# A change to a kernel

A Trainium2 kernel in raw Bass. Each change is traced through the code before it is run; then its result is given, and at the end why.

## The inputs

From the reference program:

~~~python
D_MODEL = 1024
BATCH = 1
SEQ = 512
DEPTH = 1
CONV_DIM = D_MODEL
CONV_KERNEL = 31
SSM_EXPAND = 2
SSM_DIM = SSM_EXPAND * D_MODEL
SSM_HEAD_DIM = 64
SSM_HEADS = SSM_DIM // SSM_HEAD_DIM
SSM_GROUPS = 4
SSM_STATE = 128
SSM_CONV = 4
SSM_CHUNK = 128
SSM_BC = 2 * SSM_GROUPS * SSM_STATE
FFN_DIM = 2816
FFN_CONV = 3
DN_ALPHA = (2 * DEPTH) ** 0.25
DN_BETA = (8 * DEPTH) ** -0.25
LN_EPS = 1e-5
RMS_EPS = 1e-5
IN_SIZES = (2 * CONV_DIM, SSM_DIM, SSM_DIM + SSM_BC, SSM_HEADS, D_MODEL, D_MODEL)
IN_DIM = sum(IN_SIZES)
DEPTH_2 = 2
N_META = 16
MIX_WIDTH = D_MODEL
ATTN_WIDTH = MIX_WIDTH // 2
CONV_WIDTH = MIX_WIDTH - ATTN_WIDTH
HEAD_DIM = 64
N_Q_HEADS = ATTN_WIDTH // HEAD_DIM
N_KV_HEADS = 2
GROUP = N_Q_HEADS // N_KV_HEADS
KV_WIDTH = N_KV_HEADS * HEAD_DIM
CONV_GROUPS = 8
CONV_K = 3
WINDOW = 128
BLOCK = 128
LEAD_PAD = BLOCK - N_META
ROPE_THETA = 500000.0
ROT_DIM = HEAD_DIM // 4
D_FF = 4 * D_MODEL
IN_WIDTH = ATTN_WIDTH + 2 * KV_WIDTH + 3 * CONV_WIDTH
def setup_inputs(seed=0):
    out = dict(first_inputs(seed))
    for name, value in second_inputs(seed + 1).items():
        if name != "x":
            out[name + "_2"] = value
    return out
def setup_inputs(seed=0):
    import zlib
    import numpy as np
    out = dict(_drawn_inputs(seed))
    spreads = {}
    factors = {'conv_dw_b': 4.177,
     'conv_ln_g': 3.74,
     'conv_ln_b': 7.72,
     'ssm_conv_b': 6.191,
     'ssm_d': 6.994,
     'ssm_norm_w': 3.715,
     'ffn_dw_b': 6.411,
     'sinks_2': 8.0}
    for name, (base, spread) in spreads.items():
        noise = np.random.default_rng([zlib.crc32(name.encode()), seed]).standard_normal(out[name].shape)
        drawn = base * np.exp(spread * noise) if base else spread * noise
        out[name] = __import__('jax').numpy.asarray(drawn.astype(out[name].dtype))
    for name, factor in factors.items():
        out[name] = (out[name] * factor).astype(out[name].dtype)
    return out
~~~

## The kernel

This version passes the check below. Parts that the changes do not touch are left out, as marked.

~~~python
import math
from contextlib import ExitStack
import numpy as np
import concourse.bass as bass
from concourse import mybir
F32 = mybir.dt.float32
F32R = mybir.dt.float32r
ALU = mybir.AluOpType
ACT = mybir.ActivationFunctionType
AX_X = mybir.AxisListType.X
P = 128
D = 1024
KD = D // P
T = 512
# ... lines 15 to 18 left out
GH = HEADS // GROUPS
GP = GH // 2
XBC = SSM + 2 * GROUPS * STATE
XT, BT0, CT0, XBCT = SSM // P, SSM // P, SSM // P + GROUPS, XBC // P
TAPS = 31
TAPS_AT = [0, 4, 4, 9, 10, 14, 15, 19, 20, 20]
# ... lines 25 to 35 stand in the diff
LAYERS = 2
X_PARTS = 4
DT_AT = 6
META = 16
L = T + META
# ... lines 41 to 54 left out
        self.name, self.u0, self.z0, self.n, self.nm, self.nk = name, u0, first_tiles, n, nm, nk
# ... lines 56 to 74 left out
WORK, _ = make_plan(True)
# ... lines 76 to 86 left out
    at = 0
# ... lines 88 to 102 left out
def build(nc, xT, metaT, wstream, cols_d, heads_d, const1_d, const2_d, acs_d, outT):
    ctx = ExitStack()
    with ctx:
        sems = {}
        def sem(name):
            sems[name] = ctx.enter_context(nc.semaphore(name))
            return sems[name]
# ... lines 110 to 120 left out
        ahi = fixed("ahi", KD * L, F32R)
        alo = fixed("alo", KD * L, F32R)
        mu, std, rstd = (nc.alloc_sbuf_tensor_at(name, [P, L], F32, offset=top[0] + 4 * L * j)
# ... lines 124 to 126 left out
        def at(name, off, n, dt=F32, parts=P):
            assert R + off + 4 * n <= R_END, (name, R + off + 4 * n - R_END)
            return nc.alloc_sbuf_tensor_at(name, [parts, n], dt, offset=R + off)
        TB = 4 * T
# ... lines 131 to 150 left out
        VW = T + TAPS - 1
        v0 = ssd0 + 23 * TB
        vpad = at("vpad", v0, KD * VW)
        vo0 = v0 + 4 * KD * VW + (-4 * KD * VW) % 64
        vout = at("vout", vo0, KD * T)
        t0 = ssd0 + 16 * TB
        sumsq = [std, rstd, at("sumsq2", t0, T), at("sumsq3", t0 + TB, T)]
        rst = at("rst", t0, T)
# ... lines 159 to 165 stand in the diff
        sig = [mu, std]
        cbm = at("cbm", vo0 + 8 * TB, T)
        m_slot += [at(f"m_slot{s}", vo0 + (2 * s - 2) * TB, T) for s in (2, 3)]
# ... lines 169 to 173 left out
        mixlo = at("mixlo", v0, KD * T, F32R)
        res1 = at("res1", vo0, KD * T)
# ... lines 176 to 178 left out
        res2 = at("res2", (2 * FT + 4) * TB, KD * T)
# ... lines 180 to 216 left out
        PS = ctx.enter_context(nc.psum_tensor("PS", [P, 8 * 512], F32))
        def bank(b, n=512, off=0, parts=P):
            return PS[0:parts, b * 512 + off:b * 512 + off + n]
# ... lines 220 to 255 left out
        def col(name, k):
            a = COLS[name][0]
            if isinstance(k, int):
                return cols[:, a + k:a + k + 1]
            return cols[:, bass.ds(k + a, 1)]
        def cut(t, start, n):
            return t[:, start:start + n] if isinstance(start, int) else t[:, bass.ds(start, n)]
# ... lines 263 to 275 left out
        def norm_sems(name, what="pe act dve hi lo"):
            return {a: sem(f"{name}_{a}") for a in what.split()}
        def after(eng, counter, value):
            eng.wait_ge(counter.sem, value + counter.base)
        n_in, n_conv, n_1, n_2 = ({a: Counter(s) for a, s in norm_sems(name).items()}
# ... lines 281 to 289 left out
        sig_ok, v_ok = sem("sig_ok"), sem("glu_used")
        zs_ok, yg_ok, ysq_ok, ysq_sum = sem("zs_ok"), sem("yg_ok"), sem("ysq_ok"), sem("ysq_sum")
# ... lines 292 to 299 stand in the diff
                                                                      "ffn_hi", "ffn_lo"))
        STEPS = 2 * NB
# ... lines 302 to 307 left out
        norms = {"pre": dict(sq=KD, acc=KD, pe=1, std=1, hi=KD, lo=KD), "attn": dict(hi=4, lo=4),
                 "conv": dict(sq=4, acc=4, pe=1, std=1, dve=4, hi=4, lo=4),
                 "post": dict(sq=KD + 4, acc=KD + 4, pe=2, std=2, dve=2 * KD),
                 "mpre": dict(sq=KD, acc=KD, pe=1, std=1, hi=2 * KD, lo=2 * KD),
                 "mpost": dict(sq=KD + 2, acc=KD + 2, pe=2, std=2, dve=2 * KD)}
        layer_sems = {a: sem(a) for a in per_layer}
        norm_sem = {a: norm_sems(a, " ".join(steps)) for a, steps in norms.items()}
        def layer_counters(l):
# ... lines 316 to 319 left out
            for a, steps in norms.items():
                y["n_" + a] = {e: Counter(s, l * steps[e]) for e, s in norm_sem[a].items()}
            return y
        layers = [layer_counters(l) for l in range(LAYERS)]
        FIRST = KD // 2
        SHIFTED, REST, VAR, RECIP = KD, KD + 2, KD + 3, KD + 4
        def square_read(n, k):
            return (n is n_2) * (KD - 2) + max(k, 1)
        def centred(k, pe_odd):
            return k + 1 + (0 if pe_odd else max(k - 1, 0))
        def summed(pe_odd):
            return KD + (0 if pe_odd else KD)
        block = ctx.enter_context(nc.Block())
        def hold(eng, s, value, who):
            if isinstance(s, Counter):
                s, value = s.sem, value + s.base
            if isinstance(value, int):
                assert value >= 0
                if value > 0:
                    eng.wait_ge(s, value)
            else:
                eng.wait_ge(s, value)
                eng.sem_inc(turn[who])
        def units(stage, body, first=0, end=None):
# ... lines 344 to 373 left out
        def _(pool):
            def low(u):
                pool.wait_ge(hi_ready, u + 1)
                pool.wait_ge(lo_ready, u)
                nc.gpsimd.tensor_tensor(wlo[u % 2][:, :], raw[u % 2][:, :], whi[u % 2][:, :].bitcast(F32),
                                        ALU.subtract).then_inc(lo_ready, 1)
            with pool.Fori(0, GROUPS) as g:
                def gated(j):
                    hold(pool, y_ok, g * GP + (j + 1), "pool")
                    hold(pool, zs_ok, 2 * g + (j // 2 + 1), "pool")
                    t = cut(xbc, g * (GP * T) + j * T, T)
# ... lines 385 to 398 stand in the diff
                    after(pool, n["sq"], k + 1)
                    nc.gpsimd.drain()
# ... lines 401 to 406 stand in the diff
            def passes(out, w, blk, hi, lo, first, last):
                wh, wl = (t[:, blk * P:(blk + 1) * P] for t in w)
# ... lines 409 to 411 left out
                for o, h in zip(out, lo):
# ... lines 413 to 435 left out
            def linear(stage, hi, lo, width, parts=1, ready=None, together=0, hooks=None, amid=None,
# ... lines 437 to 439 left out
                def unit(i, s):
# ... lines 441 to 445 left out
                def early(units, ks):
# ... lines 447 to 480 left out
            def spin(turns, b=7):
                for _ in range(turns):
                    nc.tensor.matmul(bank(b, 128, 384), ident, ones, start=True, stop=True)
# ... lines 484 to 486 left out
            def shifted_sums(n, ready, src, sums):
# ... lines 488 to 490 left out
                chunk_sums(src[:, (KD - 1) * T:KD * T], False, True, 7).then_inc(n["pe"].sem, 1)
# ... lines 492 to 524 left out
            def spread(n, pe_odd=True):
                after(pe, n["dve"], summed(pe_odd) + 1)
                for c in range(CHUNKS):
                    row = ident[:, 32 * c:32 * c + 1].to_broadcast([P, P])
# ... lines 529 to 709 left out
            linear(WORK["ssm_out"], yn_hi, yn_lo, T, ready=lambda k: pe.wait_ge(ylo_ok, k + 1), behind=XT // 2)
# ... lines 711 to 720 left out
            for i in range(KD // 2):
                for t in range(2):
                    hold(pe, psum_free[0], (stage.u0 + 1) // 2 + 2 * i + (t - 1), "pe")
                    for s in range(2):
                        slot = stage.slot(s)
                        hold(pe, lo_ready, stage.u0 + 4 * i + (2 * t + s + 1), "pe")
                        for k in range(FT // 2):
# ... lines 728 to 730 left out
                            if (2 * i + t, s, k) == (FIRST, 0, FT // 4):
                                first_mean(n_2, r2_ok, 0)
                            mm = passes([bank(4 + 2 * t)], w2[slot], k, [fhi[:, kk * T:(kk + 1) * T]],
# ... lines 734 to 740 stand in the diff
                    down = WORK[f"down1_{l - 1}"]
                    first_units(stage, [wx[2], w2[stage.slot(1)]], y["n_pre"], every,
                                (2, lambda: sum_half(layers[l - 1]["n_mpost"], 1, KD + 2, down.slot(0) * 4 + 3, every)))
                    unscaled_rest(y["n_pre"], stage, every, 3)
                    after(pe, y["n_pre"]["std"], 1)
                else:
                    unscaled(y["n_pre"], stage, end=3)
# ... lines 748 to 891 left out
        def _(act):
# ... lines 893 to 895 left out
            def split_first(u):
                act.wait_ge(raw_in[u % 2], 16 * (u // 2 + 1))
                nc.scalar.activation(whi[u % 2][:, :], raw[u % 2][:, :], ACT.Copy).then_inc(hi_ready, 1)
            def split_next(stage, i, s):
# ... lines 900 to 905 left out
                nc.scalar.activation(whi[slot][:, :], raw[slot][:, :], ACT.Copy).then_inc(hi_ready, 1)
            def evacuate(stage, body, first=0, end=None):
                def unit(i, s):
                    split_next(stage, i, s)
                    body(i, s, stage.slot(s))
                units(stage, unit, first, end)
            def ln_squares(n, src, beside=None, pe_odd=True):
                for k in range(KD):
# ... lines 914 to 918 left out
                    nc.scalar.activation(sq1[k % 2][:, :], src[:, k * T:(k + 1) * T], ACT.Square).then_inc(n["act"].sem, 1)
# ... lines 920 to 923 left out
            def carried(n, dst, tiles=range(FIRST, KD)):
                for k in tiles:
                    c = slice(k * T, (k + 1) * T)
                    nc.scalar.activation(dst[:, c], alo[:, c].bitcast(F32), ACT.Copy, scale=ALPHA).then_inc(n["hi"].sem, 1)
            def shifted_square(n, src, k):
# ... lines 929 to 931 left out
                nc.scalar.activation(sq1[k % 2][:, :], src[:, k * T:(k + 1) * T], ACT.Square).then_inc(n["act"].sem, 1)
            def shifted_std(n):
                after(act, n["dve"], VAR)
                nc.scalar.activation(std[:, 0:P], std[:, 2 * P:3 * P], ACT.Sqrt, bias=col("eps5", 0)
                                     ).then_inc(n["act"].sem, 1)
            def shifted_copies(n):
                after(act, n["pe"], 4)
                nc.scalar.activation(mu[:, 0:T], bank(4), ACT.Copy).then_inc(n["act"].sem, 1)
                after(act, n["pe"], 5)
                nc.scalar.activation(rstd[:, 0:T], bank(5), ACT.Copy).then_inc(n["act"].sem, 1)
            def ln_out(n, src, g, b, func, dst, hi, tiles=range(KD), pe_odd=True, count=None):
                for k in tiles:
                    after(act, n["dve"], (summed(pe_odd) + 1 if count is None else count) + k + 1)
                    nc.scalar.activation(dst(k), src[:, k * T:(k + 1) * T], func, bias=col(b, k), scale=col(g, k))
                    if hi is not None:
                        drain()
                        nc.scalar.activation(hi[:, k * T:(k + 1) * T], dst(k), ACT.Copy).then_inc(n["hi"].sem, 1)
                    else:
                        drain()
                        fold(layers[0]["n_pre"], "mix_pre_0", k)
            def split_spare(j, u):
                act.wait_ge(raw_in[u % 2], 16 * (u // 2 + 1))
                nc.scalar.activation(wx[j][0][:, :], raw[u % 2][:, :], ACT.Copy).then_inc(hi_ready, 1)
            def split_unit(u, done):
                act.wait_ge(unit_done, done)
                act.wait_ge(raw_in[u % 2], 16 * (u // 2 + 1))
                nc.scalar.activation(whi[u % 2][:, :], raw[u % 2][:, :], ACT.Copy).then_inc(hi_ready, 1)
            def square_half(n, q, h, src, span):
                after(act, n["acc"], q - 1)
                nc.scalar.activation(span.cols(sq3[q % 2], h), src, ACT.Square).then_inc(n["sq"].sem, 1)
            def root_half(n, nk, h, b, span):
                after(act, n["pe"], h + 1)
                nc.scalar.activation(span.cols(std, h), bank(b, span.n // 2), ACT.Sqrt, bias=col("eps6", 0),
                                     scale=1.0 / (nk * P)).then_inc(n["std"].sem, 1)
# ... lines 966 to 969 left out
            def square(n, k, src, span=every):
# ... lines 971 to 973 left out
                nc.scalar.activation(dst if src.shape == dst.shape else split2(dst), src, ACT.Square).then_inc(n["sq"].sem, 1)
            def root(n, nk, b, span=every):
                after(act, n["pe"], 1)
                nc.scalar.activation(span.fit(std[:, 0:span.n]), span.psum(b), ACT.Sqrt, bias=col("eps6", 0),
                                     scale=1.0 / (nk * P)).then_inc(n["std"].sem, 1)
            def fold(n, g, k, span=every):
                t = span.of(hres, k)
                nc.scalar.activation(span.of(ahi, k), t, ACT.Copy, scale=col(g, k)).then_inc(n["hi"].sem, 1)
# ... lines 982 to 994 left out
            def dt_exponential():
# ... lines 996 to 999 left out
                nc.scalar.activation(dtt[2][:, :], dtt[1][:, :], ACT.Exp, scale=-1.0).then_inc(dt_exp, 1)
            stage = WORK["xbc"]
            def xbc_unit(i, s, slot):
                for m in range(2):
                    k = 4 * i + (2 * s + m)
                    nc.scalar.activation(cut(xbc, 2048 * i + (2 * s + m) * T, T), bank(2 * slot + m), ACT.Identity,
                                         bias=col("ssm_b", k), scale=col("ssm_w", 4 * k + 3)).then_inc(conv4_acc, 1)
# ... lines 1007 to 1020 left out
            nc.scalar.activation(tok[:, :], bank(4, 256), ACT.Copy).then_inc(dt_tok, 1)
# ... lines 1022 to 1030 left out
            def x_copy(g, j):
                nc.scalar.activation(x_slot[j % 2][:, :], cut(xbc, g * (GP * T) + j * T, T), ACT.Copy).then_inc(x_ok, 1)
            def group_start(g):
                nc.scalar.activation(b_slot[:, :], cut(xbc, g * T + BT0 * T, T), ACT.Copy).then_inc(b_ok, 1)
# ... lines 1035 to 1045 left out
            for g in range(GROUPS):
# ... lines 1047 to 1066 left out
                def head(q):
# ... lines 1068 to 1075 left out
                    for c in range(CHUNKS):
                        cs = slice(c * CHUNK, (c + 1) * CHUNK)
                        nc.scalar.activation(m_slot[q % 4][:, cs], acs_b[s][:, cs], ACT.Relu,
                                             bias=tok[:, bass.ds(g * GH + (c * 32 + q), 1)], scale=-1.0)
# ... lines 1080 to 1086 left out
                def bt_copy():
                    hold(act, bt_ps, g + 1, "act")
                    hold(act, st_ps, g, "act")
                    nc.scalar.activation(bt_sb[:, 0:384], bank(2, 384), ACT.Copy).then_inc(bt_ok, 1)
# ... lines 1091 to 1129 left out
            def y_high(tiles):
                for k in tiles:
                    act.wait_ge(y_normed, k + 1)
                    nc.scalar.activation(yn_hi[:, k * T:(k + 1) * T], xbc[:, k * T:(k + 1) * T], ACT.Copy
# ... lines 1134 to 1138 left out
            table(ACT.Sqrt)
            act.wait_ge(ss_ps, 1)
            nc.scalar.activation(rst[:, :], bank(4), ACT.Sqrt, bias=col("eps5", 0), scale=1.0 / (GP * P)
# ... lines 1142 to 1176 stand in the diff
            gate(stage, 1, ga)
            ln_squares(n_conv, vout, pe_odd=False)
            gate(stage, 2, ga)
# ... lines 1180 to 1182 left out
            ln_out(n_conv, *conv_out, range(0, 4), False)
            split_next(stage, 1, 1)
            ln_out(n_conv, *conv_out, range(4, KD), False)
            sigmoids(stage, 3, ga)
            def mix_unit(i, s, slot):
                for m in range(2):
                    hold(act, mix_ok, 4 * i + (2 * s + m + 1), "act")
                    c = 2048 * i + (2 * s + m) * T
                    nc.scalar.activation(cut(mixhi, c, T), cut(gb, c, T), ACT.Copy).then_inc(mixhi_ok, 1)
            evacuate(WORK["conv_out"], mix_unit)
            stage_w = WORK["w_o"]
            carried(n_1, res1)
            split_next(stage_w, 0, 0)
            split_next(stage_w, 0, 1)
            table(ACT.Sqrt)
            split_next(stage_w, 1, 0)
            for k in range(KD - 1):
                shifted_square(n_1, res1, k)
            split_next(stage_w, 1, 1)
            shifted_std(n_1)
            ln_out(n_1, res1, "ln1_g", "ln1_b", ACT.Identity, lambda k: res1[:, k * T:(k + 1) * T], ahi, count=RECIP)
            stage_u = WORK["ffn_up"]
            def up_unit(i, s, slot):
                for m in range(2):
                    k = 2 * i + (s + m * FT)
                    hold(act, flo_ok, 2 * i, "act")
                    nc.scalar.activation(fg[s][m][:, :], bank(2 * slot + m), ACT.Identity, bias=col("ffn_b", k),
                                         scale=col("ffn_w", 3 * k + 2)).then_inc(fa_ok, 1)
# ... lines 1211 to 1213 left out
                nc.scalar.activation(cut(fhi, 2 * T * i + s * T, T), fg[s][1][:, :], ACT.Copy).then_inc(fhi_ok, 1)
            evacuate(stage_u, up_unit)
            stage_d = WORK["ffn_down"]
# ... lines 1217 to 1219 left out
            last = stage_d.n - 1
            for u in range(last):
                split_next(stage_d, u // 2, u % 2)
                if u < KD - FIRST:
                    carried(n_2, res2, [FIRST + u])
                if u % 2 and u // 2 >= FIRST:
                    for k in range(KD)[0 if u // 2 == FIRST else u // 2:u // 2 + 1]:
                        shifted_square(n_2, res2, k)
            split_next(stage_d, last // 2, last % 2)
            shifted_std(n_2)
            act.wait_ge(meta_in, 16)
            hview = [hres[:, k * L + META:(k + 1) * L] for k in range(KD)]
            shifted_copies(n_2)
            ln_out(n_2, res2, "ln2_g", "ln2_b", ACT.Identity, lambda k: hview[k], None, count=RECIP)
            for l, y in enumerate(layers):
                after(act, y["pad_ok"], 1)
                act.dma_start(const2[:, :], const2_d).then_inc(const2_in, 16)
                stage = WORK[f"in_{l}"]
                near, far = stage.slot(1) * 4, stage.slot(0) * 4
                span, n0 = span_of(l), first_step(l)
                for u in range(3):
                    slot = stage.slot(u % 2)
                    if l and u == 1:
                        for k in range(KD):
                            square(y["n_pre"], k, every.of(hres, k))
# ... lines 1245 to 1275 left out
                def token_rms(b):
# ... lines 1277 to 1280 left out
                    nc.scalar.activation(small[:, 48 + b:49 + b], small[:, 48 + b:49 + b], ACT.Sqrt, bias=col("eps6", 0),
                                         scale=1.0 / 512).then_inc(y["astd_ok"].sem, 1)
                def turned_y(b):
                    after(act, y["yt_ps"], b - n0 // 2 + 1)
                    t0_, skip = max(b * WIN - LEAD, 0), LEAD if b == 0 else 0
                    for j in range(4):
                        o = nc.scalar.activation(ya[:, j * L + t0_:j * L + t0_ + WIN - skip],
                                                 bank(far if b == NB - 1 else far + 3, WIN - skip, j * P + skip), ACT.Copy,
                                                 scale=col(f"attn_g_{l}", j))
# ... lines 1290 to 1333 left out
                def out_half(u, h, m):
# ... lines 1335 to 1340 left out
                    src = bank(split_banks(stage, span, u) + 2 * m + h, span.n // 2)
# ... lines 1342 to 1371 left out
                W = span.n
                for h in range(2):
# ... lines 1374 to 1386 left out
                    def first_relus(s):
                        act.wait_ge(unit_done, stage.u0 + s + 1)
                        for m in range(2):
                            rows = rl[2 * s + m][:, 0:W]
# ... lines 1391 to 1452 left out
        def _(dve):
            drain = nc.vector.drain
            v = nc.vector
            def low(s, n, after_pool=None):
                hold(dve, hi_ready, n + 1, "dve")
                if after_pool is not None:
                    dve.wait_ge(lo_ready, after_pool)
                v.tensor_tensor(wlo[s][:, :], raw[s][:, :], whi[s][:, :].bitcast(F32), ALU.subtract
                                ).then_inc(lo_ready, 1)
            def low_at(u, after_pool=False):
                low(u % 2, u, u if after_pool else None)
            def low_next(stage, i, s):
                low(stage.slot(s), 2 * i + (stage.u0 + s + 2))
            def tap(acc, ps, w, sh, n=T):
                return v.scalar_tensor_tensor(acc[:, sh:n], ps[:, 0:n - sh], w, acc[:, sh:n], ALU.mult, ALU.add)
            def layer_norm(n, src, hi, lo, each=None, pe_odd=True, units=(), late=None, rows=None):
                after(dve, n["pe"], 1)
                for k in range(KD + 1):
                    if k < KD:
                        t = src[:, k * T:(k + 1) * T]
                        v.scalar_tensor_tensor(t, bank(4), -1.0 / D, t, ALU.mult, ALU.add).then_inc(n["dve"].sem, 1)
# ... lines 1474 to 1476 left out
                    elif k > 1 and not pe_odd:
                        after(dve, n["act"], k)
                        drain()
                        v.tensor_tensor(acc1[:, :], acc1[:, :], sq1[(k - 1) % 2][:, :], ALU.add).then_inc(n["dve"].sem, 1)
# ... lines 1481 to 1483 left out
                v.reciprocal(rstd[:, 0:P], std[:, 0:P]).then_inc(n["dve"].sem, 1)
                if rows is None:
                    after(dve, n["pe"], KD + 2 if pe_odd else 3)
                    rows = bank(5)
                else:
                    after(dve, n["act"], KD + 2)
                def act_low(k):
# ... lines 1491 to 1494 left out
                    v.tensor_tensor(lo[:, c], src[:, c], hi[:, c].bitcast(F32), ALU.subtract).then_inc(n["lo"].sem, 1)
                for k in range(KD):
                    t = src[:, k * T:(k + 1) * T]
                    v.tensor_tensor(t, t, rows, ALU.mult).then_inc(n["dve"].sem, 1)
# ... lines 1499 to 1513 left out
            def shifts(n, src, b):
                after(dve, n["pe"], 1)
                drain()
                for k in (FIRST, FIRST + 1, *range(FIRST), *range(FIRST + 2, KD)):
                    o = shift(n, src, k, b)
# ... lines 1519 to 1521 left out
            def square_sum(n, k, sums):
                after(dve, n["act"], k + 1)
                drain()
                v.tensor_tensor(sums[:, :], sq1[0][:, :] if k == 1 else sums[:, :], sq1[k % 2][:, :], ALU.add
                                ).then_inc(square_sums, 1)
            def shifted_sum(src, k, done):
# ... lines 1528 to 1534 stand in the diff
                after(dve, n["pe"], 2)
                v.tensor_scalar(mu[:, 0:P], bank(7, P), 1.0 / D, None, ALU.mult).then_inc(n["dve"].sem, 1)
                drain()
                v.scalar_tensor_tensor(std[:, P:2 * P], mu[:, 0:P], 1.0 / D, bank(7, P), ALU.mult, ALU.mult)
                drain()
                after(dve, n["pe"], 3)
                v.scalar_tensor_tensor(std[:, 2 * P:3 * P], bank(6, P), 1.0 / D, std[:, P:2 * P], ALU.mult, ALU.subtract
# ... lines 1542 to 1560 stand in the diff
                    v.tensor_tensor(lo[:, c], src[:, c], ahi[:, c].bitcast(F32), ALU.subtract).then_inc(n["lo"].sem, 1)
# ... lines 1562 to 1572 stand in the diff
                        act_low(k - 1)
                if each is None:
                    act_low(KD - 1)
            def add_up(tile, done):
                drain()
                v.tensor_tensor(acc1[:, :], acc1[:, :], tile, ALU.add).then_inc(done, 1)
            def lows(n, k, src, first, span=every):
                after(dve, n["hi"], k + 1)
                v.tensor_tensor(span.of(alo, first + k), src, span.of(ahi, first + k).bitcast(F32), ALU.subtract
                                ).then_inc(n["lo"].sem, 1)
            def add_square(n, k, span=every):
# ... lines 1584 to 1586 left out
                if k == 0:
                    v.tensor_copy(a, q).then_inc(n["acc"].sem, 1)
                else:
                    v.tensor_tensor(a, a, q, ALU.add).then_inc(n["acc"].sem, 1)
# ... lines 1591 to 1594 left out
            def add_square_half(n, q, h, span):
# ... lines 1596 to 1598 left out
                v.tensor_tensor(a, a, span.cols(sq3[q % 2], h), ALU.add).then_inc(n["acc"].sem, 1)
            def residual_half(n, g, span, h, hn, hg, beside):
# ... lines 1601 to 1603 left out
                def low_half(k):
                    if hn is not None:
                        after(dve, hn["hi"], h * KD + k + 1)
                        v.scalar_tensor_tensor(span.half(alo, k, h), span.half(hres, k, h), col(hg, k),
                                               span.half(ahi, k, h).bitcast(F32), ALU.mult, ALU.subtract
                                               ).then_inc(hn["lo"].sem, 1)
                for k in range(KD):
# ... lines 1611 to 1613 left out
                    v.tensor_tensor(r, r, t, ALU.add).then_inc(n["dve"].sem, 1)
# ... lines 1615 to 1619 left out
            def fold(n, g, k, span):
                after(dve, n["hi"], k + 1)
                v.scalar_tensor_tensor(span.of(alo, k), span.of(hres, k), col(g, k), span.of(ahi, k).bitcast(F32),
                                       ALU.mult, ALU.subtract).then_inc(n["lo"].sem, 1)
# ... lines 1624 to 1627 left out
            def residual(n, g, span, each):
                row_scale(n, span)
                for k in range(KD):
# ... lines 1631 to 1633 left out
                    v.tensor_tensor(h, h, t, ALU.add).then_inc(n["dve"].sem, 1)
                    each(k)
            def folding(n, g, span=every):
                def each(k):
                    if k:
                        fold(n, g, k - 1, span)
                    if k == KD - 1:
                        fold(n, g, k, span)
                return each
# ... lines 1643 to 1650 left out
            def long_taps(tiles, a, b, start=None):
                for w in range(a, b) if start is None else [start + k for k in range(a, b)]:
                    drain()
                    for u in tiles:
                        src, acc = cut(vpad, u * VW + w, T), cut(vout, u * T, T)
                        wc = col("conv_w", u * TAPS + w)
                        if isinstance(w, int) and w == 0:
                            v.tensor_scalar(acc, src, wc, col("conv_b", u), ALU.mult, ALU.add)
                        else:
                            v.scalar_tensor_tensor(acc, src, wc, acc, ALU.mult, ALU.add)
# ... lines 1661 to 1700 left out
            def dt_sums():
# ... lines 1702 to 1705 left out
                v.scalar_tensor_tensor(dt_[:, :], q_[:, :], 2.0, x_[:, :], ALU.mult, ALU.add).then_inc(dt_ready, 1)
# ... lines 1707 to 1721 left out
            v.scalar_tensor_tensor(ends[:, 0:128], tok[:, 0:128], -1.0, bank(5, 128), ALU.mult, ALU.add
                                   ).then_inc(end_in, 1)
            units(stage, xbc_unit, DT_AT + 2)
            dve.wait_ge(ends_ok, 1)
# ... lines 1726 to 1732 stand in the diff
                    t = cut(xbc, g * (GP * T) + j * T, T)
                    e = c_slot[j % 2][:, CHUNK:T]
                    v.tensor_tensor(e, bank(2 + j % 2, T - CHUNK, CHUNK), e, ALU.mult)
                    v.scalar_tensor_tensor(t, t, col("ssm_d", g * GP + j), bank(j % 2), ALU.mult, ALU.add)
                    drain()
                    t = cut(xbc, g * (GP * T) + (j * T + CHUNK), T - CHUNK)
                    v.tensor_tensor(t, t, e, ALU.add).then_inc(y_ok, 1)
# ... lines 1740 to 1798 left out
            def gated_sums(tiles):
                for k in tiles:
                    acc = sumsq[k // GP][:, 0:T]
# ... lines 1802 to 1834 left out
            def y_low(k):
# ... lines 1836 to 1839 left out
                v.tensor_tensor(yn_lo[:, c], xbc[:, c], yn_hi[:, c].bitcast(F32), ALU.subtract).then_inc(ylo_ok, 1)
# ... lines 1841 to 1856 left out
            for i in range(0, KD // 2):
                for s in range(2):
                    w0, w1 = (n + 1) // 2 * s, n if s else (n + 1) // 2
                    low_next(stage_s, i, s)
                    long_taps(late_tiles, w0, w0 + 2, n * i + TAPS_GATE)
                    hold(dve, ring_ok, 2 * i + (s + 1), "dve")
                    t = cut(gb, 2 * T * i + s * T, T)
                    v.tensor_tensor(t, t, ring[s][:, :], ALU.mult).then_inc(ring_used, 1)
                    long_taps(late_tiles, w0 + 2, w1, n * i + TAPS_GATE)
                    w = LAST_TAPS[2] + 2 * (2 * i + s)
                    long_taps([KD - 1], w, min(w + 2, TAPS))
            stage_a = WORK["gate_a"]
            drain()
# ... lines 1870 to 1878 stand in the diff
            def mix_unit(i, s):
                slot = stage_c.slot(s)
                g = stage_c.u0 + s + 1
                for m in range(2):
# ... lines 1883 to 1891 left out
                    v.tensor_tensor(cut(gb, c, T), cut(gb, c, T), cut(ga, c, T), ALU.add).then_inc(mix_ok, 1)
# ... lines 1893 to 1900 left out
            def w_o_tile(k):
# ... lines 1902 to 1912 left out
                if m == 0 and k >= FIRST:
                    o.then_inc(n_1["dve"].sem, 1)
                elif m == 1:
                    o.then_inc(psum_free[stage_w.slot(u % 2)], 1)
                    if k >= FIRST:
                        drain().then_inc(n_1["dve"].sem, 1)
# ... lines 1919 to 1942 left out
            def up_unit(i, s):
# ... lines 1944 to 1948 left out
                for m in range(2):
# ... lines 1950 to 1953 left out
                    tap(fg[s][m], bank(2 * slot + m), col("ffn_w", 3 * k), 2).then_inc(
# ... lines 1955 to 1965 left out
            stage_d = WORK["ffn_down"]
            v.memset(acc1[:, :], 0.0)
            def down_tile(k):
# ... lines 1969 to 1974 left out
                dve.wait_ge(unit_done, 2 * k + stage_d.u0 + 2)
# ... lines 1976 to 1978 left out
                else:
                    v.tensor_tensor(res2[:, c], res2[:, c], bank(4 + 2 * t), ALU.add).then_inc(n_2["dve"].sem, 1)
                    drain().then_inc(psum_free[0], 1)
                drain().then_inc(psum_free[1], 1)
                if k < FIRST:
                    v.scalar_tensor_tensor(res2[:, c], alo[:, c].bitcast(F32), ALPHA, res2[:, c], ALU.mult, ALU.add)
                    add_up(res2[:, c], r2_ok)
                if k < KD - 1:
                    low(stage_d.slot(1), 2 * k + stage_d.u0 + 3)
                if FIRST < k < KD - 1:
                    shifted_sum(res2, k, r2_ok)
                if k == FIRST:
                    for q in (1, 2, 3, 4):
                        square_sum(n_2, q, sums_2)
                elif FIRST < k < KD - 1:
# ... lines 1994 to 2000 stand in the diff
                v.memset(vch[:, 0:WIN + LEAD], 0.0)
                v.memset(vtok[:, 0:P], 0.0)
# ... lines 2003 to 2020 left out
                def rope(j):
# ... lines 2022 to 2028 left out
                    v.tensor_tensor(dst, rot[:, 0:L], rot[:, L:2 * L], ALU.add).then_inc(y["rope_ok"].sem, 1)
# ... lines 2030 to 2038 left out
                def conv(j):
                    acc, up_ = yconv[:, j * L:(j + 1) * L], upad[j % 2]
# ... lines 2041 to 2047 left out
                def b_gate(j):
# ... lines 2049 to 2053 left out
                    acc = split2(yconv[:, j * L:(j + 1) * L])
                    drain()
                    v.tensor_tensor(acc, acc, wide(near + 2 * m), ALU.mult).then_inc(y["yc_ok"].sem, 1)
# ... lines 2057 to 2060 left out
                v.tensor_tensor(vt, vt, rstd[:, :], ALU.mult).then_inc(y["vch_ok"].sem, 1)
# ... lines 2062 to 2181 left out
                W = span.n
                for h in range(2):
                    stage = WORK[f"up{h}_{l}"]
                    rl_ok, f_ok, f2hi_ok, f2lo_ok = (y[f"{a}{h}"] for a in ("rl_ok", "f_ok", "f2hi_ok", "f2lo_ok"))
                    def up_body(i, s):
# ... lines 2187 to 2194 left out
                        for m in range(2):
                            c = 4 * W * i + (2 * s + m) * W
                            hold(dve, f2hi_ok, 4 * i + (2 * s + m + 1), "dve")
                            v.tensor_tensor(cut(f2lo, c, W), rl[2 * s + m][:, 0:W], cut(f2hi, c, W).bitcast(F32),
                                            ALU.subtract).then_inc(f2lo_ok.sem, 1)
# ... lines 2200 to 2206 left out
                for u in range(KD - 2):
# ... lines 2208 to 2210 left out
                    v.tensor_tensor(t, t, span.tile(slot, 0), ALU.add).then_inc(psum_free[slot], 1)
# ... lines 2212 to 2264 left out
    def pairs(stage, b, order=None):
# ... lines 2266 to 2308 left out
        "conv_b": _tiles(i["conv_dw_b"][0]), "conv_ln_g": _tiles(i["conv_ln_g"][0]),
        "conv_ln_b": _tiles(i["conv_ln_b"][0]), "ssm_w": taps(i["ssm_conv_w"][0]), "ssm_b": _tiles(i["ssm_conv_b"][0]),
        "ssm_d": _tiles(np.repeat(i["ssm_d"][0], HEAD_P)), "ssm_norm": _tiles(i["ssm_norm_w"][0]),
        "ln1_g": _tiles(i["ln1_g"][0]), "ln1_b": _tiles(i["ln1_b"][0]), "ffn_w": taps(i["ffn_dw_w"][0]),
# ... lines 2313 to 2375 left out
~~~

## The check

Each version is built for the chip and then run in the instruction-level simulator with its race detector on. The run must end, and the outputs must be finite and agree with the reference within bounds. A version can fail by a data race, a semaphore race, a deadlock, NaN or inf, wrong values, a read of memory that it has not written, or a refusal by the build. The simulator fills memory that was never written with NaN and refuses most reads of bytes that still belong to an earlier tile.

## Change 1, to the kernel above

~~~diff
--- before.py
+++ after.py
@@ -25,11 +25,7 @@
 LAST_TAPS = [9, 13, 16]
 LOWS_AT = (3, 10)
 TAPS_GATE = 3
-POOL_TILE = KD - 2
 FIRST_TAPS = 3
-POOL_TAPS = 3
-POOL_TURNS = KD
-POOL_ENDS = 1 + POOL_TURNS * POOL_TAPS
 FFN = 2816
 FT = FFN // P
 ALPHA = 2.0 ** 0.25
@@ -159,7 +155,6 @@
         ring = [at(f"ring{s}", t0 + s * TB, T) for s in range(2)]
         ysq = [at(f"ysq{s}", t0 + (4 + s) * TB, T) for s in range(2)]
         ysq4 = [at(f"ysq4{s}", ssd0 + b * TB, T) for s, b in enumerate((4, 5, 6, 11))]
-        prod = ysq + [at("prod2", v0, T)]
         sq1 = ysq
         acc1 = at("acc1", t0 + 6 * TB, T)
         sums_1, sums_2 = at("sums_1", t0, T), at("sums_2", t0 + 7 * TB, T)
@@ -292,8 +287,7 @@
         ss_ps, ss_std, ss_rec, ss_bc = sem("ss_ps"), sem("ss_std"), sem("ss_rec"), sem("ss_bc")
         y_normed, yhi_ok, ylo_ok = sem("y_normed"), sem("yhi_ok"), sem("ylo_ok")
         xin_ok, vout_ok = sem("xin_ok"), sem("vout_ok")
-        prod_ok, prod_used, vout_first, ring_ok, ring_used = (sem(a) for a in (
-            "tap_prod", "tap_used", "tap_first", "ring_ok", "ring_used"))
+        ring_ok, ring_used = sem("ring_ok"), sem("ring_used")
         mix_ok, mixhi_ok, mixlo_ok = sem("mix_ok"), sem("mixhi_ok"), sem("mixlo_ok")
         r1_ok, r2_ok, square_sums = sem("r1_ok"), sem("r2_ok"), sem("square_sums")
         fa_ok, ft_ok, fs_ok, ff_ok, fhi_ok, flo_ok = (sem(a) for a in ("ffn_acc", "ffn_tap0", "ffn_silu", "ffn_prod",
@@ -385,14 +379,6 @@
                     nc.gpsimd.tensor_tensor(t, t, zs[j][:, :], ALU.mult).then_inc(yg_ok, 1)
                 for j in range(GP):
                     gated(j)
-            pool.wait_ge(vout_first, 1)
-            with pool.Fori(0, POOL_TURNS // 2) as i:
-                for s in range(2):
-                    for w in range(POOL_TAPS):
-                        acc = vout[:, POOL_TILE * T:(POOL_TILE + 1) * T]
-                        hold(pool, prod_ok, 2 * POOL_TAPS * i + (POOL_TAPS * s + w + 1), "pool")
-                        nc.gpsimd.drain()
-                        nc.gpsimd.tensor_tensor(acc, acc, prod[w][:, :], ALU.add).then_inc(prod_used, 1)
             def add_squares(n, span):
                 a = acc2[:, 0:span.n]
                 for k in range(1, KD):
@@ -401,6 +387,7 @@
                     nc.gpsimd.tensor_tensor(a, sq3[0][:, 0:span.n] if k == 1 else a, sq3[k % 2][:, 0:span.n], ALU.add
                                             ).then_inc(n["acc"].sem, 2 if k == 1 else 1)
             low(WORK["ffn_up"].u0 + 1)
+            low(WORK["in_0"].u0 + 1)
             add_squares(layers[0]["n_pre"], every)
         @block.tensor
         def _(pe):
@@ -734,7 +721,7 @@
                                         [flo[:, kk * T:(kk + 1) * T]], kk == 0, kk == FT - 1)
                         mm.then_inc(unit_done, 1)
             shifted_rows(n_2, r2_ok, res2, sums_2)
-            spin(16, 6)
+            spin(11, 6)
             for l, y in enumerate(layers):
                 stage = WORK[f"in_{l}"]
                 if l:
@@ -1142,35 +1129,16 @@
                                  ).then_inc(ss_std, 1)
             sigmoids(stage, 0, gb, 4)
             gate(stage, 1, gb)
-            def products(ns, start=0):
-                for n in ns:
-                    if not isinstance(start, int) or n >= POOL_TAPS:
-                        hold(act, prod_used, start + (n - POOL_TAPS + 1), "act")
-                    tap = start + (n + 1)
-                    nc.scalar.activation(prod[n % POOL_TAPS][:, :], cut(vpad, tap + POOL_TILE * VW, T), ACT.Copy,
-                                         scale=col("conv_w", tap + POOL_TILE * TAPS)).then_inc(prod_ok, 1)
-            nc.scalar.activation(vout[:, POOL_TILE * T:(POOL_TILE + 1) * T], vpad[:, POOL_TILE * VW:POOL_TILE * VW + T],
-                                 ACT.Identity, bias=col("conv_b", POOL_TILE), scale=col("conv_w", POOL_TILE * TAPS)
-                                 ).then_inc(vout_first, 1)
-            early = 3 * POOL_TAPS - 1
-            products(range(0, 2 * POOL_TAPS - 1))
             y_high(range(0, 3))
             gate(stage, 2, gb)
             y_high(range(3, 9))
             gate(stage, 3, gb)
             y_high(range(9, XT))
-            products(range(2 * POOL_TAPS - 1, early))
             def ssm_out_unit(i, s, slot):
                 hold(act, ring_used, 2 * i, "act")
                 nc.scalar.activation(ring[s][:, :], bank(2 * slot), ACT.Copy).then_inc(psum_free[slot], 1)
                 drain().then_inc(ring_ok, 1)
-            def ssm_out_unit_tap(i, s, slot):
-                ssm_out_unit(i, s, slot)
-                products(range(early + s * POOL_TAPS, early + (s + 1) * POOL_TAPS), 2 * POOL_TAPS * i)
-            stage = WORK["ssm_out"]
-            evacuate(stage, ssm_out_unit_tap, 0, POOL_TURNS - 3)
-            products(range(POOL_TURNS * POOL_TAPS - 1, POOL_TURNS * POOL_TAPS))
-            evacuate(stage, ssm_out_unit, POOL_TURNS - 3, stage.n)
+            evacuate(WORK["ssm_out"], ssm_out_unit)
             stage = WORK["gate_a"]
             conv_out = (vout, "conv_ln_g", "conv_ln_b", ACT.Silu, lambda k: vout[:, k * T:(k + 1) * T], chi)
             gate(stage, 0, ga)
@@ -1528,7 +1496,7 @@
                 a = src[:, FIRST * T:(FIRST + 1) * T] if k == FIRST + 1 else acc1[:, :]
                 drain()
                 v.tensor_tensor(acc1[:, :], a, src[:, k * T:(k + 1) * T], ALU.add).then_inc(done, 1)
-            def shifted_norm(n, src, lo, each, rows, copied, unit=None):
+            def shifted_norm(n, src, lo, each, rows, copied):
                 t = src[:, (KD - 1) * T:KD * T]
                 drain()
                 v.tensor_tensor(sq1[(KD - 1) % 2][:, :], t, t, ALU.mult).then_inc(n["dve"].sem, 1)
@@ -1542,19 +1510,13 @@
                                        ).then_inc(n["dve"].sem, 1)
                 after(dve, n["act"], KD)
                 v.reciprocal(rstd[:, 0:P], std[:, 0:P]).then_inc(n["dve"].sem, 1)
-                def rest_off(k):
+                def rest_off(k, row):
                     t = src[:, k * T:(k + 1) * T]
-                    v.tensor_tensor(t, t, rows[1], ALU.subtract)
-                if copied:
-                    after(dve, n["act"], KD + 1)
-                else:
-                    after(dve, n["pe"], 4)
-                rest_off(0)
-                rest_off(1)
-                if copied:
-                    after(dve, n["act"], KD + 2)
-                else:
-                    after(dve, n["pe"], 5)
+                    v.tensor_tensor(t, t, row, ALU.subtract)
+                after(dve, n["pe"], 4)
+                rest_off(0, bank(4))
+                rest_off(1, bank(4))
+                after(dve, n["pe"], 5)
                 def act_low(k):
                     after(dve, n["hi"], FIRST + k + 1)
                     c = slice(k * T, (k + 1) * T)
@@ -1562,11 +1524,11 @@
                 for k in range(KD):
                     t = src[:, k * T:(k + 1) * T]
                     drain()
-                    v.tensor_tensor(t, t, rows[0], ALU.mult).then_inc(n["dve"].sem, 1)
-                    if k == 0 and unit is not None:
-                        low_at(unit)
+                    v.tensor_tensor(t, t, rows[0] if k else bank(5), ALU.mult).then_inc(n["dve"].sem, 1)
+                    if k == 0 and copied:
+                        after(dve, n["act"], KD + 2)
                     if k < KD - 2:
-                        rest_off(k + 2)
+                        rest_off(k + 2, rows[1])
                     if each is not None:
                         each(k)
                     elif k:
@@ -1726,7 +1688,7 @@
             dve.wait_ge(conv4_out, XBCT)
             dve.wait_ge(scratch_in, 32)
             stage = WORK["z_glu"]
-            late_tiles = [u for u in range(2, KD, 2) if u != POOL_TILE]
+            late_tiles = [u for u in range(2, KD, 2)]
             for g in range(0, GROUPS):
                 def y_out(j):
                     hold(dve, y_mm, g * GH + 2 * (j + 1), "dve")
@@ -1870,9 +1832,6 @@
             for u in (*late_tiles, KD - 1):
                 add_up(vout[:, u * T:(u + 1) * T], vout_ok)
             low_at(stage_a.u0 + 2)
-            dve.wait_ge(prod_used, POOL_TURNS * POOL_TAPS)
-            long_taps([POOL_TILE], POOL_ENDS, TAPS)
-            add_up(vout[:, POOL_TILE * T:(POOL_TILE + 1) * T], vout_ok)
             low_at(stage_a.u0 + 3)
             layer_norm(n_conv, vout, chi, clo, pe_odd=False, units=(stage_a.u0 + 4,), late=(4, stage_a.u0 + 5))
             stage_c = WORK["conv_out"]
@@ -1994,7 +1953,7 @@
                     square_sum(n_2, k, sums_2)
             for k in range(KD):
                 down_tile(k)
-            shifted_norm(n_2, res2, None, folding(layers[0]["n_pre"], "mix_pre_0"), (rstd[:, 0:T], mu[:, 0:T]), True, stage_d.u0 + stage_d.n + 1)
+            shifted_norm(n_2, res2, None, folding(layers[0]["n_pre"], "mix_pre_0"), (rstd[:, 0:T], mu[:, 0:T]), True)
             for l, y in enumerate(layers):
                 v.memset(qpad[:, :].rearrange("p (j t) -> p j t", j=4)[:, :, 0:LEAD], 0.0)
                 v.memset(kpad[:, 0:WIN + LEAD], 0.0)
~~~

### Trace

1. The diff, hunk by hunk.
- Constants: `POOL_TILE` (6), `POOL_TAPS`, `POOL_TURNS`, `POOL_ENDS` removed.
- `prod` removed; it aliased `ysq` and `prod2` at `v0`.
- Semaphores `tap_prod`, `tap_used`, `tap_first` removed.
- Pool: the tap loop on `vout` tile 6 removed; `low(WORK["in_0"].u0 + 1)` added (`wlo`, `raw`, `whi`, `hi_ready`, `lo_ready`).
- PE: `spin(16, 6)` becomes `spin(11, 6)`, bank 6.
- ScalarE: `products` and the first write of `vout` tile 6 removed; one `evacuate` over `ssm_out`.
- VectorE `shifted_norm`: `unit` dropped; `rest_off(0)` and `rest_off(1)` read `bank(4)`, the k = 0 multiply reads `bank(5)`; waits on `n["pe"]` 4 and 5; the wait on `n["act"]` moves into the loop.
- `late_tiles` becomes [2, 4, 6].
- VectorE tail for tile 6 removed, with its `add_up`.
- The `n_2` call loses the unit argument; `copied` stays True.

2. Does `vout_ok` keep its count? Before: `(*late_tiles, KD - 1)` = 2, 4, 7, plus the separate tile 6: four increments. After: 2, 4, 6, 7: four again. `add_up` sums into `acc1`, so the order only changes rounding.

3. Is tile 6 still fully convolved? `long_taps` with `w == 0` writes `acc` through `tensor_scalar(acc, src, wc, col("conv_b", u), ...)`, which replaces ScalarE's removed first write. Tile 6 now follows every `long_taps(late_tiles, ...)` call made after the new definition, as tiles 2 and 4 do. The calls that cover the first taps of `late_tiles`, and the wait for `vpad` tile 6, are left out.

4. The waits that go with the removed blocks: Pool's `vout_first` and `prod_ok`, ScalarE's `prod_used`, VectorE's `wait_ge(prod_used, 24)`. Each removed semaphore loses its increments and its waits together, so none is left unmet. `ysq` loses a writer, which only removes overlaps. The removed Pool `hold` calls inside `Fori` also did `sem_inc(turn[who])`; any wait on `turn` is left out. In `ssm_out`, `evacuate` now covers units 0 to `stage.n` with the body that ran on all of them before: `ring_ok` and `psum_free` counts are unchanged.

5. The moved low pass. Let U = `stage_d.u0 + stage_d.n + 1`, the unit VectorE handled before; `WORK["in_0"].u0 + 1` equals U if `in_0` follows `ffn_down`, and `make_plan` is left out. Pool runs `wait_ge(hi_ready, u + 1)` then `wait_ge(lo_ready, u)`, then increments `lo_ready` to U + 1. The second wait places it after unit U − 1, so `lo_ready` still counts in order up to there. Could VectorE's next low, unit U + 2's predecessor U + 1, overtake it? It waits `hi_ready` ≥ U + 2; whether it passes `after_pool` is left out. The increment total is unchanged: one removed, one added.

6. Pool's neighbours: `low(ffn_up.u0 + 1)` before, `add_squares` after. `add_squares` now also waits for `hi_ready` ≥ U + 1, which ScalarE raises in its `ffn_down` splits or lines left out; no printed line makes that wait on `n_pre["acc"]`. GpSimd operands are SBUF only, so legal.

7. `spin(11, 6)` writes `bank(6, 128, 384)` with start and stop and raises no semaphore. It only shortens a warm-up.

8. `shifted_norm` for `n_1` (`copied` False). Before: waits `pe` 4, `pe` 5, reading `rows`. After: the same waits, with `bank(4)` and `bank(5)` named outright. ScalarE's `n_1` sequence (`shifted_std`, `ln_out`) calls no `shifted_copies`, so VectorE is the only printed reader there. Each new instruction has one PSUM input and one SBUF input, fp32, [128, 512]: legal.

9. `shifted_norm` for `n_2` (`copied` True). `n["act"]` counts: seven `shifted_square` increments (k = 0 to 6) give 7, `shifted_std` gives 8 = KD, the `mu` copy 9, the `rstd` copy 10. ScalarE:
`after(act, n["pe"], 4)` then `activation(mu[:, 0:T], bank(4), ACT.Copy)`.
VectorE, new:
`after(dve, n["pe"], 4)` then `rest_off(0, bank(4))`, `rest_off(1, bank(4))`.
Both engines are released by the same PE increment, value 4, and both read all 128 partitions and 512 columns of bank 4.

10. Does anything order the two reads? Before its bank 4 reads VectorE's last wait on ScalarE is `after(dve, n["act"], KD)`, value 8, met by `shifted_std`, which comes before the copy. The old `after(dve, n["act"], KD + 1)` is removed. On ScalarE, between `shifted_std` and the copy stand `act.wait_ge(meta_in, 16)` and `after(act, n["pe"], 4)`; neither comes from VectorE's `rest_off`, which increments nothing. All these lines are printed, and neither direction has an edge.

11. Bank 5 is the same. ScalarE: `after(act, n["pe"], 5)`, `activation(rstd[:, 0:T], bank(5), ACT.Copy)`. VectorE: `after(dve, n["pe"], 5)`, `drain()`, the k = 0 multiply by `bank(5)`. The wait `after(dve, n["act"], KD + 2)` now comes after that multiply, so it orders nothing for it.

12. Is read against read harmful? The Trainium skill, "PSUM — Partial Sum Buffer", states that two engines on one bank and quadrant at once raise a collision error, a ScalarE read with a VectorE read included, that the hardware does not arbitrate, and that colliding readers mostly get wrong data. Steps 10 and 11 therefore give two unordered pairs, on banks 4 and 5. The old code avoided both by having VectorE read only the SBUF copies `mu` and `rstd`.

13. The remaining reads. `rest_off(k + 2, rows[1])` for k = 0 to 5 and `rows[0]` for k = 1 to 7 follow the wait for `act` 10, so `mu` and `rstd` are written first. ScalarE's overwrite of `mu` and `rstd[:, 0:P]` follows `pe` 4 and 5, which `spread`-like lines left out tie to VectorE. `n["dve"]` increments are unchanged: `ln_out` waits RECIP + k + 1 = 13 to 20. ScalarE's copies wait only on PE and the DMA, so the moved wait forms no cycle. Values: bank 4 equals `mu`, bank 5 equals `rstd`.

14. Weighing. Steps 2 to 8 show no fault in printed lines; the open points are the first taps of tile 6 (step 3), any wait on `turn` (step 4) and the `lo_ready` order (step 5), all resting on omitted code. The missing order between ScalarE's and VectorE's reads of bank 4, then bank 5, in the `n_2` norm holds on every schedule and is met before any later `lo_ready` overtaking. The forecast is a PSUM bank conflict reported as a data race, at `rest_off(0, bank(4))` against the `mu` copy.

Verdict before the run: it fails with a data race (chance of passing: 20 in 100).

### Result

The version failed with a data race.

~~~text
PsumBankConflict: PSUM bank conflict (core 0): Activation READ(PS) and the earlier DVE READ(PS) both use PSUM bank 4, partitions 0-31, and nothing orders them: the earlier instruction is DVE instruction #983 and engine Activation is only synchronized with DVE instructions through #980.
Prior Instruction I-17973 : DVE TensorTensor out=[dt.float32@res2_124_set+512:[[4096, 128], [1, 512]]] in=[dt.float32@res2_124_set+512:[[4096, 128], [1, 512]], dt.float32@PS_set+2048:[[4096, 128], [1, 512]]] op=AluOpType.subtract 
Current Instruction I-14841 : ACT Activation wait:S[ln2_pe]>=4 out=[dt.float32@mu_59_set:[[528, 128], [1, 512]]] in=[dt.float32@PS_set+2048:[[4096, 128], [1, 512]], 0, 1, 0] func=ActivationFunctionType.Copy  update:S[ln2_act]++1
~~~

## Trying a fix

Steps 10 and 11 found it. DVE #983 is `rest_off(1, bank(4))` (`res2_124_set+512`, `PS_set+2048`); the Activation is the `mu` copy waiting `ln2_pe` >= 4, ordered only through #980. Both copies must follow VectorE's direct reads, whose last one already increments `n["dve"]`.

~~~diff
--- before.py
+++ after.py
@@ -923,4 +923,5 @@
                                      ).then_inc(n["act"].sem, 1)
             def shifted_copies(n):
+                after(act, n["dve"], RECIP + 1)
                 after(act, n["pe"], 4)
                 nc.scalar.activation(mu[:, 0:T], bank(4), ACT.Copy).then_inc(n["act"].sem, 1)
~~~

The k = 0 multiply raises `n["dve"]` to `RECIP + 1` = 13, after both bank 4 reads and its own bank 5 read. VectorE waits for `act` 10 only afterwards, so the printed lines form no cycle, and no count changes. The risk is a second fault: Pool's moved `low` may be overtaken on `lo_ready` by a later VectorE low in lines left out. A pass is somewhat more likely than not. Chance of passing: 66 in 100.

The patched version passed the check.

The pass confirms that the wait for `RECIP + 1` orders VectorE's direct reads of banks 4 and 5 before both copies, though the patched version was not run on a chip. It cures the fault and keeps the direct reads. The `mu` copy gives up its overlap with the bank 5 multiply, which it need not follow. "Both copies must follow" is too strong: copies ordered before those reads would also be safe.

## Why change 1 failed

The rule comes from the Trainium skill, "PSUM — Partial Sum Buffer": two engines may not use one bank and quadrant at once, two reads included. A chip would be harmed where the two reads overlap in time: a collision error, with readers mostly getting wrong data. Before the change VectorE read only `mu` and `rstd` here, after its waits for `act` 9 and 10, so ScalarE alone read banks 4 and 5 at this point of the `n_2` norm.

The trace in hindsight. Steps 9, 10 and 12 decided it. The message names `rest_off(1, …)`, the later of the two reads, where step 14 named `rest_off(0, bank(4))`; the cause is the same. The bank 5 pair of step 11 was never reported, since the run stopped at bank 4; the patched version orders both pairs with one wait, and neither was tested alone. Steps 3, 4, 5, 6 and 13 rested in part on left-out lines. The patched version leaves tile 6's taps, the moved low pass and `turn` as change 1 made them, and it passes, which settles those doubts for the simulator only.

To carry over. When a change makes VectorE read a PSUM bank directly instead of ScalarE's SBUF copy, check whether ScalarE still reads that bank in a quadrant that VectorE reads too, and require an order between the two reads, in either direction, by a semaphore or a chain of them. Waiting on the same PE increment does not order them.
